# A change to a kernel

A Trainium2 kernel in Tile. Each change is traced through the code before it is run; then its result is given, and at the end why.

## The inputs

From the reference program:

~~~python
D_MODEL = 2048
BATCH = 1
SEQ = 256
DEPTH = 2
N_A = DEPTH // 2
N_B = DEPTH - N_A
MEM_LEN = 256
RET_HEADS = 8
RET_DK = D_MODEL // 16
RET_DV = 2 * RET_DK
RET_CHUNK = 128
RET_THETA_BASE = 10000.0
DIL_CONFIG = ((128, 1), (512, 4), (2048, 16))
DIL_HEADS = 16
DIL_DH = D_MODEL // 16
DIL_BLOCK = 128
MEM_HEADS = 4
MEM_DH = D_MODEL // 8
EPS = 1e-6
RET_QK_W = RET_HEADS * RET_DK
RET_V_W = RET_HEADS * RET_DV
DIL_W = DIL_HEADS * DIL_DH
MEM_W = MEM_HEADS * MEM_DH
MIX_W_A = RET_V_W + MEM_W
MIX_W_B = DIL_W + MEM_W
IN_W_A = 2 * RET_QK_W + 2 * RET_V_W + 2 * MEM_W
IN_W_B = len(DIL_CONFIG) * DIL_W + DIL_W + 2 * MEM_W
KV_W = 2 * len(DIL_CONFIG) * DIL_W
kernel_name = "yoco_retention_dilated_hybrid"
_drawn_inputs = setup_inputs
def setup_inputs(seed: int = 0) -> dict:
    key = jax.random.key(seed)
    ks = jax.random.split(key, 14)
    f32 = jnp.float32
    def w(k, shape, fan_in):
        return jax.random.normal(k, shape, f32) * (fan_in ** -0.5)
    def gain(k, shape):
        return 1.0 + 0.02 * jax.random.normal(k, shape, f32)
    return {
        "x": jax.random.normal(ks[0], (BATCH, SEQ, D_MODEL), f32),
        "mem": jax.random.normal(ks[1], (BATCH, MEM_LEN, D_MODEL), f32),
        "norm_a": gain(ks[2], (N_A, D_MODEL)),
        "w_in_a": w(ks[3], (N_A, D_MODEL, IN_W_A), D_MODEL),
        "w_out_a": w(ks[4], (N_A, MIX_W_A, D_MODEL), MIX_W_A),
        "norm_b": gain(ks[5], (N_B, D_MODEL)),
        "w_in_b": w(ks[6], (N_B, D_MODEL, IN_W_B), D_MODEL),
        "w_out_b": w(ks[7], (N_B, MIX_W_B, D_MODEL), MIX_W_B),
        "w_mem_kv": w(ks[8], (DEPTH, D_MODEL, 2 * MEM_W), D_MODEL),
        "mem_norm_g": gain(ks[9], (D_MODEL,)),
        "kv_norm_g": gain(ks[10], (D_MODEL,)),
        "w_kv": w(ks[11], (D_MODEL, KV_W), D_MODEL),
        "final_norm_g": gain(ks[12], (D_MODEL,)),
    }
def setup_inputs(seed=0):
    import zlib
    import numpy as np
    out = dict(_drawn_inputs(seed))
    spreads = {}
    factors = {'norm_a': 3.069, 'norm_b': 8.0, 'mem_norm_g': 8.0, 'kv_norm_g': 8.0, 'final_norm_g': 2.906}
    for name, (base, spread) in spreads.items():
        noise = np.random.default_rng([zlib.crc32(name.encode()), seed]).standard_normal(out[name].shape)
        drawn = base * np.exp(spread * noise) if base else spread * noise
        out[name] = __import__('jax').numpy.asarray(drawn.astype(out[name].dtype))
    for name, factor in factors.items():
        out[name] = (out[name] * factor).astype(out[name].dtype)
    return out
~~~

## The kernel

This version passes the check below. Lines that stand in the diff are not repeated here, as marked.

~~~python
from collections import deque
from contextlib import ExitStack
import concourse.bass as bass
import concourse.tile as tile
from concourse import mybir
from concourse._compat import with_exitstack
from concourse.masks import make_identity
F32 = mybir.dt.float32
F32R = mybir.dt.float32r
AF = mybir.ActivationFunctionType
ALU = mybir.AluOpType
AX = mybir.AxisListType
P = 128
D = 2048
S = 256
KT = D // P
# ... lines 17 to 31 stand in the diff
    nc = tc.nc
    pe, act, dve, pool, sp = nc.tensor, nc.scalar, nc.vector, nc.gpsimd, nc.sync
# ... lines 34 to 48 stand in the diff
        return flat(t).rearrange("p (t c) -> p t c", t=2)
    def half(t, i):
        return flat(t)[:, i * 512:(i + 1) * 512]
    def two(ps):
        return ps.rearrange("p (a b) -> p a b", a=2)
    def twice(b):
        return b.unsqueeze(1).to_broadcast([P, 2, S])
    def bank():
        return att.tile([P, 512], F32, name="att")
    def split(hi, lo, src):
        act.copy(hi, src)
        dve.tensor_tensor(lo, src, hi.bitcast(F32), ALU.subtract)
    def mm3(o, ah, al, bh, bl, first, last):
        pe.matmul(o, lhsT=ah, rhs=bh, start=first, stop=False, skip_group_check=True)
        pe.matmul(o, lhsT=ah, rhs=bl, start=False, stop=False, skip_group_check=True)
        pe.matmul(o, lhsT=al, rhs=bh, start=False, stop=last, skip_group_check=True)
    pending = deque()
    def step():
        while pending:
            try:
                next(pending[0])
                return
            except StopIteration:
                pending.popleft()
    def drain():
        while pending:
            step()
    gain = const.tile([P, 4, KT], F32, name="gain")
    GA, GB, GM, GK = range(4)
    act.dma_start(out=gain[:, GM, :], in_=g_mem)
    warm = small.tile([P, 2], F32, name="warm", bufs=1)
    dve.memset(warm, 0.0)
    act.activation(warm, warm, AF.Tanh)
    ones = const.tile([P, P], F32, name="ones")
    dve.memset(ones, 1.0)
    warm_ps = bank()
    for _ in range(10):
        pe.matmul(warm_ps[:, 0:P], lhsT=ones, rhs=ones, start=True, stop=True)
    ident = const.tile([P, P], F32, name="ident")
    make_identity(nc, ident)
    mhalf = const.tile([P, 2], F32, name="mhalf")
    dve.memset(mhalf, -0.5)
    for i, g in ((GA, g_a), (GB, g_b), (GK, g_kv)):
        pool.dma_start(out=gain[:, i, :], in_=g)
    rope_t = const.tile([P, 2, S], F32, name="rope_t")
    pool.dma_start(out=rope_t, in_=rope)
    mask_t = const.tile([P, 2, 512], F32, name="mask_t")
    pool.dma_start(out=mask_t, in_=mask)
    class Norm:
        def __init__(self, name):
            self.name = name
            self.n = 0
        def add(self, src):
            for i in range(src.shape[-1] // 512):
                sq = tmp.tile([P, 512], F32, name="sm")
                act.activation(sq, src[:, i * 512:(i + 1) * 512], AF.Square)
                for a in range(2):
                    sv = sq[:, a * S:(a + 1) * S]
                    if self.n == 0:
                        self.sq = const.tile([P, S], F32, name="sqsum")
                        dve.tensor_copy(self.sq, sv)
                    else:
                        dve.tensor_tensor(self.sq, self.sq, sv, ALU.add)
                    self.n += 1
                yield
        def finish(self):
            ps = bank()
            for t in range(2):
                pe.matmul(ps[:, t:t + 1], lhsT=self.sq[:, t * P:(t + 1) * P], rhs=ones[:, 0:1],
                          start=(t == 0), stop=(t == 1), skip_group_check=True)
            self.rstd(ps[:, 0:2])
            self.spread()
        def rstd(self, ss):
            self.r = const.tile([P, 2], F32, name=f"r_{self.name}")
            dve.tensor_scalar(self.r, ss, 1.0 / D, EPS, ALU.mult, ALU.add)
            pool.tensor_tensor(self.r, self.r, mhalf, ALU.pow)
        def spread(self):
            ps = bank()
            for t in range(2):
                dg = tmp.tile([P, 512], F32, name="p")[:, 0:P]
                dve.tensor_scalar(dg, ident, self.r[:, t:t + 1], None, ALU.mult)
                pe.matmul(ps[:, t * P:(t + 1) * P], lhsT=ones, rhs=dg, start=(t == 0), stop=(t == 1), skip_group_check=True)
            self.b = const.tile([P, S], F32, name="nb", bufs=2)
            act.copy(self.b, ps[:, 0:S])
        def factors(self):
            nm = self.name
            self.bh = const.tile([P, S], F32, name="nbh")
            dve.tensor_scalar(self.bh, self.b, 0.5, None, ALU.mult)
            for f, v in (("hr", 0.5), ("sc", 1.0 / 16.0), ("nsc", -1.0 / 16.0), ("nsd", -ISQ)):
                o = const.tile([P, 2], F32, name=f"{f}_{nm}")
                dve.tensor_scalar(o, self.r, v, None, ALU.mult)
                setattr(self, f, o)
    class SplitCols:
        def __init__(self, src, g):
            self.src, self.g, self.raw, self.parts = src, g, {}, {}
        def load(self, i):
            if i not in self.raw:
                self.raw[i] = big_tile()
                sp.dma_start(out=self.raw[i], in_=self.src[:, i])
            return self.raw[i]
# ... lines 149 to 159 stand in the diff
            for _ in self.halves(i):
                pass
            return self.parts[i]
    class SplitMix:
        def __init__(self):
            self.m, self.parts = {}, {}
        def tile(self, j):
            self.m[j] = big_tile()
# ... lines 168 to 259 stand in the diff
        return h, l
    def rows_scaled(ps, r):
        o = rows(big_tile())
        for t in range(2):
            act.activation(o[:, t, :], ps[t], AF.Copy, scale=r[:, t:t + 1])
        return o
    def rows_scaled2(ps, r):
        h, l = big_pair()
        h, l = rows(h), rows(l)
        for t in range(2):
            act.activation(h[:, t, :], ps[t], AF.Copy, scale=r[:, t:t + 1])
            dve.scalar_tensor_tensor(l[:, t, :], ps[t], r[:, t:t + 1], h[:, t, :].bitcast(F32), ALU.mult, ALU.subtract)
        return h, l
    def gate_rows(ps, hr):
        o = rows(big_tile())
        for t in range(2):
# ... lines 276 to 294 stand in the diff
            dve.tensor_tensor(b[0:64], s_[64:128], twice(sinr)[64:128], ALU.mult)
# ... lines 296 to 301 stand in the diff
        ps_p = {}
        def scores(t):
            ts = slice(t * P, (t + 1) * P)
            ps = bank()
            for hd in range(2):
                for dt in range(2):
                    i = 2 * hd + dt
                    mm3(ps[:, hd * S:(hd + 1) * S], q[0][:, i, ts], q[1][:, i, ts], k[0][:, i, :], k[1][:, i, :], i == 0, i == 3)
            mx = small.tile([P, 2], F32, name="mx")
            dve.reduce_max(mx, two(ps), AX.X)
            nm = small.tile([P, 2], F32, name="nm")
            dve.tensor_scalar(nm, mx, nrm.nsc[:, t:t + 1], None, ALU.mult)
            p = tmp.tile([P, 512], F32, name="p")
            ls = small.tile([P, 2], F32, name="ls")
            for hd in range(2):
                act.activation(p[:, hd * S:(hd + 1) * S], ps[:, hd * S:(hd + 1) * S], AF.Exp,
                               bias=nm[:, hd:hd + 1], scale=nrm.sc[:, t:t + 1], accum_out=ls[:, hd:hd + 1])
            rl = small.tile([P, 2], F32, name="rl")
            dve.reciprocal(rl, ls)
            for hd in range(2):
                hs = slice(hd * S, (hd + 1) * S)
                dve.tensor_scalar(p[:, hs], p[:, hs], rl[:, hd:hd + 1], None, ALU.mult)
            ps_p[t] = p
        def turn(t):
            pt = bank()
            for i in range(4):
                pe.transpose(pt[:, i * P:(i + 1) * P], ps_p[t][:, i * P:(i + 1) * P], ident)
            pv = pt.rearrange("p (a b) -> p a b", a=4)
            ts = slice(t * P, (t + 1) * P)
            split(ph[:, :, ts], pl[:, :, ts], pv)
        def mixed(hd):
            po = bank()
            for dt in range(2):
                cs = slice(hd * S + dt * P, hd * S + (dt + 1) * P)
                for mt in range(2):
                    mm3(po[:, dt * S:(dt + 1) * S], v[0][:, mt, cs], v[1][:, mt, cs], ph[:, 2 * hd + mt, :], pl[:, 2 * hd + mt, :],
                        dt == 0 and mt == 0, dt == 1 and mt == 1)
            dve.tensor_tensor(half(m, hd), po, half(gt, hd), ALU.mult)
        scores(0)
        yield
        scores(1)
        yield
        yield
        turn(0)
        yield
        turn(1)
        yield
        yield
        mixed(0)
        yield
        mixed(1)
        yield
    def retention(h0, u, q, k, v, gt, hr, m):
        sd, mx = {}, {}
        def scores(i):
            dc = tmp.tile([P, 512], F32, name="sm")
            sp.dma_start(out=dc, in_=decay[h0 + i])
            ps = bank()
            for kt in range(2):
                ks = slice(kt * P, (kt + 1) * P)
                mm3(ps[:, kt * S:(kt + 1) * S], k[0][:, u + i, ks], k[1][:, u + i, ks], q[0][:, u + i, :], q[1][:, u + i, :], kt == 0, kt == 1)
            s = tmp.tile([P, 512], F32, name="p")
            dve.tensor_tensor(s, ps, dc, ALU.mult)
            sh = tmp.tile([P, 2, S], F32R, name="ph")
            sl = tmp.tile([P, 2, S], F32R, name="pl")
            split(flat(sh), flat(sl), s)
            sd[i] = (sh, sl)
        def values(i):
            sh, sl = sd[i]
            es = slice(i * S, (i + 1) * S)
            po = bank()
            for t in range(2):
                ts = slice(t * P, (t + 1) * P)
                for kt in range(2):
                    mm3(po[:, t * S:(t + 1) * S], sh[:, kt, ts], sl[:, kt, ts], v[0][:, kt, es], v[1][:, kt, es],
                        t == 0 and kt == 0, t == 1 and kt == 1)
            sq = small.tile([P, 2], F32, name="sq")
            junk = tmp.tile([P, 512], F32, name="sm")
            for t in range(2):
                act.activation(junk[:, t * S:(t + 1) * S], po[:, t * S:(t + 1) * S], AF.Square, accum_out=sq[:, t:t + 1])
            cf = small.tile([P, 2], F32, name="cf")
            dve.tensor_scalar(cf, sq, 1.0 / 256.0, EPS, ALU.mult, ALU.add)
            pool.tensor_tensor(cf, cf, mhalf[:, 0:2], ALU.pow)
            dve.tensor_tensor(cf, cf, hr, ALU.mult)
            mx[i] = tmp.tile([P, 512], F32, name="p12")
            for t in range(2):
                dve.scalar_tensor_tensor(mx[i][:, t * S:(t + 1) * S], po[:, t * S:(t + 1) * S], cf[:, t:t + 1], gt[:, t, es],
                                         ALU.mult, ALU.mult)
        def turn(i):
            ps = bank()
            for dt in range(2):
                for t in range(2):
                    pe.transpose(ps[:, dt * S + t * P:dt * S + (t + 1) * P], mx[i][:, t * S + dt * P:t * S + (dt + 1) * P], ident)
            act.copy(half(m, i), ps)
        scores(0)
        yield
        scores(1)
        yield
        yield
        values(0)
        yield
        values(1)
        yield
        yield
        turn(0)
        yield
        turn(1)
        yield
    def dilated(q, k, v, gt, nsd, m):
        ps_p, pt_ = {}, {}
        def scores(hd, t):
            ts = slice(t * P, (t + 1) * P)
            ps = bank()
            mm3(ps[:, 0:S], q[0][0][:, hd, ts], q[0][1][:, hd, ts], k[0][0][:, hd, :], k[0][1][:, hd, :], True, False)
            for i in (1, 2):
                pe.matmul(ps[:, P + i * P:2 * P + i * P], lhsT=q[i][:, hd, ts], rhs=k[i][:, hd, ts],
                          start=False, stop=(i == 2), skip_group_check=True)
            sm = tmp.tile([P, 512], F32, name="sm")
            mn = small.tile([P, 1], F32, name="mn")
            dve.tensor_tensor_reduce(out=sm, in0=ps, in1=mask_t[:, t, :], scale=nsd[:, t:t + 1], scalar=3.0e38,
                                     op0=ALU.add, op1=ALU.min, accum_out=mn)
            p = tmp.tile([P, 512], F32, name="p")
            ls = small.tile([P, 1], F32, name="ls1")
            act.activation(p, sm, AF.Exp, bias=mn, scale=-1.0, accum_out=ls)
            rl = small.tile([P, 1], F32, name="rl1")
            dve.reciprocal(rl, ls)
            dve.tensor_scalar(p, p, rl, None, ALU.mult)
            ps_p[hd, t] = p
        def turn(hd, t):
            ts = slice(t * P, (t + 1) * P)
            if t == 0:
                pt_[hd] = (tmp.tile([P, 2, S], F32R, name="ph"), tmp.tile([P, 2, S], F32R, name="pl"),
                           tmp.tile([P, 2, S], F32, name="p12"))
            ph, pl, p12 = pt_[hd]
            pt = bank()
            for i in range(4):
                pe.transpose(pt[:, i * P:(i + 1) * P], ps_p[hd, t][:, i * P:(i + 1) * P], ident)
            pv = pt.rearrange("p (a b) -> p a b", a=4)
            split(ph[:, :, ts], pl[:, :, ts], pv[:, 0:2, :])
            act.copy(p12[:, :, ts], pv[:, 2:4, :])
        def mixed(hd):
            hs = slice(hd * P, (hd + 1) * P)
            ph, pl, p12 = pt_[hd]
            po = bank()[:, 0:S]
            for kt in range(2):
                mm3(po, v[0][0][:, kt, hs], v[0][1][:, kt, hs], ph[:, kt, :], pl[:, kt, :], kt == 0, False)
            for i in (1, 2):
                for t in range(2):
                    ts = slice(t * P, (t + 1) * P)
                    pe.matmul(po[:, ts], lhsT=v[i][:, t, hs], rhs=p12[:, i - 1, ts], start=False, stop=(i == 2 and t == 1),
                              skip_group_check=True)
            dve.tensor_tensor(m[:, hd, :], po, gt[:, hd, :], ALU.mult)
        units = [(hd, t) for hd in range(4) for t in range(2)]
        for n in range(len(units) + 4):
            if n < len(units):
                scores(*units[n])
                yield
            if 0 <= n - 1 < len(units):
                hd, t = units[n - 1]
                turn(hd, t)
                yield
# ... lines 463 to 496 stand in the diff
            yield from n_x.add(flat(xs.raw[i]))
        n_x.finish()
        yield
        n_x.factors()
        dve.tensor_tensor(cosr, cosr, n_x.b, ALU.mult)
        dve.tensor_tensor(sinr, sinr, n_x.b, ALU.mult)
        yield
        for i in range(4):
# ... lines 505 to 541 stand in the diff
    part = const.tile([P, 2, 4], F32, name="part")
    ORDER = (4, 5, 0, 1, 2, 3)
    for c in range(4):
        xr = rows(big_tile())
        sp.dma_start(out=xr, in_=x[:, :, c * 512:(c + 1) * 512])
        ps = dense(mix, w_oa, c, order=ORDER)
        for t in range(2):
            dve.tensor_tensor(xr[:, t, :], xr[:, t, :], ps[t], ALU.add)
# ... lines 550 to 557 stand in the diff
        dve.tensor_reduce(ss, part, AX.X, ALU.add)
        n_y.rstd(ss)
        yield
        n_y.spread()
        n_y.factors()
        yield
    pending.append(norm_y())
    mkb2, mvb2 = {}, {}
    def split_big_rows(o):
        h, l = big_pair()
        h, l = rows(h), rows(l)
        f = "p t c -> p (t c)"
        split(h.rearrange(f), l.rearrange(f), o.rearrange(f))
        return h, l
    def split_kv(c):
        mkb2[c] = split_big(mk_b[c])
        yield
        h, l = split_big_rows(mv_b[c])
        mvb2[c] = (h, l)
        yield
# ... lines 578 to 600 stand in the diff
        y = x1[c][:, t, :]
        dve.tensor_tensor(y, y, ps, ALU.add)
        junk = tmp.tile([P, 512], F32, name="sm")
        act.activation(junk, y, AF.Square, accum_out=part2[:, t, c:c + 1])
    def gain_chunk(c, t, gf):
        y = x1[c][:, t, :]
        dve.tensor_tensor(y, y, gf, ALU.mult)
    def finish_rows(t, gf):
        ss = small.tile([P, 1], F32, name="ss1")
        dve.tensor_reduce(ss, part2[:, t, :], AX.X, ALU.add)
        r = small.tile([P, 1], F32, name="rf")
        dve.tensor_scalar(r, ss, 1.0 / D, EPS, ALU.mult, ALU.add)
        pool.tensor_tensor(r, r, mhalf[:, 0:1], ALU.pow)
        gain_chunk(3, t, gf)
        for c in range(4):
            y = x1[c][:, t, :]
            if c % 2:
                act.activation(y, y, AF.Copy, scale=r)
            else:
                dve.tensor_scalar(y, y, r, None, ALU.mult)
            sp.dma_start(out=out[:, t, c * 512:(c + 1) * 512], in_=y)
    for c in range(4):
        gf = tmp.tile([P, 512], F32, name="p12")
        sp.dma_start(out=gf, in_=g_f[0:1, c * 512:(c + 1) * 512].broadcast_to([P, 512]))
        if c < 3:
            ps = dense(mix, w_ob, c, order=ORDER)
            for t in range(2):
                finish_chunk(c, t, ps[t])
                gain_chunk(c, t, gf)
        else:
            def first_half(ps0):
                finish_chunk(3, 0, ps0)
                finish_rows(0, gf)
            ps = dense(mix, w_ob, c, order=ORDER, both=12, after=first_half)
            finish_chunk(3, 1, ps[1])
            finish_rows(1, gf)
def _perm(np):
    t = np.arange(S)
    p = (t % 4) * 64 + ((t // 4) % 4) * 16 + t // 16
    order = np.empty(S, np.int64)
    order[p] = t
    return order
def _tables(np):
    f = np.float32
    t = _perm(np)
    inv = (f(1.0) / (f(10000.0) ** np.linspace(0.0, 1.0, 64, dtype=f))).astype(f)
    ang = t.astype(f)[:, None] * inv[None, :]
    c, s = np.cos(ang).T.astype(f), np.sin(ang).T.astype(f)
    rope = np.empty((P, 2, S), f)
    rope[:64, 0], rope[64:, 0] = c, c
    rope[:64, 1], rope[64:, 1] = s, -s
    rel = t[None, :] - t[:, None]
    lg = np.log1p(-(f(2.0) ** (f(-5.0) - np.arange(8, dtype=f)))).astype(np.float64)
    dec = np.where(rel >= 0, np.exp(np.maximum(rel, 0)[None] * lg[:, None, None]), 0.0) * 128.0 ** -0.5
    decay = dec.astype(f).reshape(8, 2, P, S).transpose(0, 2, 1, 3)
    d = t[:, None] - t[None, :]
    ok = [(d >= 0) & (d <= 128)] + [(d >= 0) & (d % n == 0) for n in (4, 16)]
    mask = np.empty((P, 2, 512), f)
    for tt in range(2):
        r = slice(tt * P, (tt + 1) * P)
        mask[:, tt, 0:256] = np.where(ok[0][r], 0.0, -1e30)
# ... lines 662 to 678 stand in the diff
        return a.T.reshape(4, 4, P, S).transpose(2, 0, 1, 3)
    def col_gain(g):
        return np.asarray(g).reshape(KT, P).T
    xp, mp = np.asarray(x)[0][order], np.asarray(mem)[0]
# ... lines 683 to 694 stand in the diff
        arrays[f"in_{name}_dram"] = a
        args.append(nc.dram_tensor(f"in_{name}_dram", a.shape, mybir.dt.from_np(a.dtype), kind="ExternalInput").ap())
    args.append(nc.dram_tensor("out_0_dram", (P, 2, D), F32, kind="ExternalOutput").ap())
    with tile.TileContext(nc) as tc:
        yoco_trunk_kernel(tc, *args)
    r = run_bass_kernel_spmd(nc, [arrays], core_ids=[0])
    got = r.results[0]["out_0_dram"].transpose(1, 0, 2).reshape(S, D)
    res = np.empty_like(got)
    res[order] = got
    return res[None]
~~~

## The check

Each version is built for the chip and then run in the instruction-level simulator with its race detector on. The run must end, and the outputs must be finite and agree with the reference within bounds. A version can fail by a data race, a semaphore race, a deadlock, NaN or inf, wrong values, a read of memory that it has not written, or a refusal by the build. The simulator fills memory that was never written with NaN and refuses most reads of bytes that still belong to an earlier tile. Tile gives a tile its slot at its first write; tiles of one tag take their slots in the order in which the code first writes them, while other ready work may be reordered; a deadlock over slots is found when the kernel is built. The race detector takes semaphore waits and drains, with what follows from them, as order. Queue order serves between TensorE's matmuls and transposes, except in the row-tile case below; on another engine it does not order a compute instruction's write after an earlier compute instruction's read, whatever the distance. It also counts as data races, when nothing orders them, two engines on one PSUM bank and 32-partition quadrant, reads included; two matmuls from different row tiles of one tiling mode into one bank and quadrant; and two Pool instructions in which different Q7 cores both read or both write the same 16 partitions, the cores being counted from each operand's start partition. A wait on an engine's compute instruction covers its earlier compute instructions. Most reads of SBUF or PSUM bytes last written under another tensor's name are refused, padding included.

## Change 1, to the kernel above

~~~diff
--- before.py
+++ after.py
@@ -17,15 +17,14 @@
 EPS = 1e-6
 ISQ = float(128.0) ** -0.5
 AHEAD = 100
-LOAD = 2
-RAW = 5
+RAW = 6
 BIG = 34
 @with_exitstack
 def yoco_trunk_kernel(
     ctx: ExitStack,
     tc: tile.TileContext,
     x, xt, memt,
-    w_a, w_oa, w_b, w_ob, w_mem, w_kv,
+    w_ac, w_ar, w_oa, w_b, w_ob, w_mk, w_mv, w_kc, w_vr,
     g_a, g_b, g_mem, g_kv, g_f,
     rope, decay, mask, out,
 ):
@@ -34,15 +33,23 @@
     const = ctx.enter_context(tc.tile_pool(name="const", bufs=1))
     big = ctx.enter_context(tc.tile_pool(name="big", bufs=BIG))
     wraw = ctx.enter_context(tc.tile_pool(name="wraw", bufs=RAW))
-    wspl = ctx.enter_context(tc.tile_pool(name="wspl", bufs=4))
+    wspl = ctx.enter_context(tc.tile_pool(name="wspl", bufs=3))
     tmp = ctx.enter_context(tc.tile_pool(name="tmp", bufs=2))
     small = ctx.enter_context(tc.tile_pool(name="small", bufs=4))
-    acc = ctx.enter_context(tc.tile_pool(name="acc", bufs=4, space=bass.MemoryType.PSUM))
+    acc = ctx.enter_context(tc.tile_pool(name="acc", bufs=2, space=bass.MemoryType.PSUM))
     att = ctx.enter_context(tc.tile_pool(name="att", bufs=4, space=bass.MemoryType.PSUM))
     def big_tile(dt=F32):
         return big.tile([P, 4, 256], dt, name="big")
     def big_pair():
         return big_tile(F32R), big_tile(F32R)
+    def cols_pair():
+        return [big.tile([P, 2, 2, S], F32R, name="big") for _ in range(2)]
+    def xh(part, a):
+        return part[a // 2][:, a % 2, 0, :]
+    def xl(part, a):
+        return part[a // 2][:, a % 2, 1, :]
+    def xhl(part, a):
+        return part[a // 2][:, a % 2].rearrange("p h s -> p (h s)")
     def flat(t):
         return t.rearrange("p a b -> p (a b)")
     def rows(t):
@@ -149,11 +156,11 @@
         def halves(self, i):
             if i not in self.parts:
                 rv = self.load(i)
-                self.parts[i] = h, l = big_pair()
+                self.parts[i] = part = cols_pair()
                 for a in range(4):
                     gs = gain[:, self.g, 4 * i + a:4 * i + a + 1]
-                    act.activation(h[:, a, :], rv[:, a, :], AF.Copy, scale=gs)
-                    dve.scalar_tensor_tensor(l[:, a, :], rv[:, a, :], gs, h[:, a, :].bitcast(F32), ALU.mult, ALU.subtract)
+                    act.activation(xh(part, a), rv[:, a, :], AF.Copy, scale=gs)
+                    dve.scalar_tensor_tensor(xl(part, a), rv[:, a, :], gs, xh(part, a).bitcast(F32), ALU.mult, ALU.subtract)
                     if a % 2:
                         yield
         def __getitem__(self, i):
@@ -168,92 +175,119 @@
             return self.m[j]
         def halves(self, j):
             if j not in self.parts:
-                self.parts[j] = h, l = big_pair()
+                self.parts[j] = part = cols_pair()
                 for i in range(2):
-                    split(half(h, i), half(l, i), half(self.m[j], i))
+                    split(part[i][:, :, 0, :], part[i][:, :, 1, :], self.m[j][:, 2 * i:2 * i + 2, :])
                     yield
         def __getitem__(self, j):
             for _ in self.halves(j):
                 pass
             return self.parts[j]
     loaded = deque()
-    def weights(w, c, j, g, keep=False):
-        res = []
-        for i in range(4):
-            if i % LOAD == 0:
-                if loaded:
-                    raw = loaded.popleft()
-                else:
-                    raw = wraw.tile([P, LOAD, 512], F32, name="raw")
-                    sp.dma_start(out=raw, in_=w[c, j, :, i:i + LOAD, :])
-            if keep:
-                kept = flat(big_tile(F32R))
-                wh, wl = kept[:, 0:512], kept[:, 512:1024]
-            else:
-                wh = wspl.tile([P, 512], F32R, name="wh")
-                wl = wspl.tile([P, 512], F32R, name="wl")
-            src = raw[:, i % LOAD, :]
-            with tc.high_priority(AHEAD):
-                if g is None:
-                    split(wh, wl, src)
-                else:
-                    gs = gain[:, g, 4 * j + i:4 * j + i + 1]
-                    act.activation(wh, src, AF.Copy, scale=gs)
-                    dve.scalar_tensor_tensor(wl, src, gs, wh.bitcast(F32), ALU.mult, ALU.subtract)
-            res.append((wh, wl))
-        return res
-    def dense(xs, w, c, g=None, transposed=False, order=(0, 1, 2, 3), both=None, after=None):
-        ps = [acc.tile([P, 512], F32, name="acc") for _ in range(2)]
+    def split_weights(src, g, k0, n, wh, wl):
+        with tc.high_priority(AHEAD):
+            if g is None:
+                split(wh, wl, src)
+                return
+            w = src.shape[-1] // n
+            for i in range(n):
+                cs = slice(i * w, (i + 1) * w)
+                gs = gain[:, g, k0 + i:k0 + i + 1]
+                act.activation(wh[:, cs], src[:, cs], AF.Copy, scale=gs)
+                dve.scalar_tensor_tensor(wl[:, cs], src[:, cs], gs, wh[:, cs].bitcast(F32), ALU.mult, ALU.subtract)
+    def weights(src, g, k0, n, keep=False):
+        fresh = not loaded
+        if fresh:
+            raw = wraw.tile([P, 1024], F32, name="raw")
+            sp.dma_start(out=raw, in_=src)
+        else:
+            raw = loaded.popleft()
+        if keep:
+            wh, wl = flat(big_tile(F32R)), flat(big_tile(F32R))
+        else:
+            wh = wspl.tile([P, 1024], F32R, name="wh")
+            wl = wspl.tile([P, 1024], F32R, name="wl")
+        w = 1024 // n
+        if fresh:
+            split_weights(raw, g, k0, n, wh, wl)
+        else:
+            for i in range(n):
+                cs = slice(i * w, (i + 1) * w)
+                split_weights(raw[:, cs], g, k0 + i, 1, wh[:, cs], wl[:, cs])
+        return [(wh[:, i * w:(i + 1) * w], wl[:, i * w:(i + 1) * w]) for i in range(n)]
+    def dense_cols(xs, w, c, evict, g=None):
+        for i in range(2):
+            ps = acc.tile([P, 2, 2, S], F32, name="acc")
+            for j in range(4):
+                part = xs[j]
+                for a, (wh, wl) in enumerate(weights(w[c, i, j], g, 4 * j, 4)):
+                    first, last = j == 0 and a == 0, j == 3 and a == 3
+                    for ct in range(2):
+                        cs = slice(ct * P, (ct + 1) * P)
+                        pe.matmul(ps[:, ct].rearrange("p h s -> p (h s)"), lhsT=wh[:, cs], rhs=xhl(part, a),
+                                  start=first, stop=False, skip_group_check=True)
+                        pe.matmul(ps[:, ct, 0, :], lhsT=wl[:, cs], rhs=xh(part, a),
+                                  start=False, stop=last, skip_group_check=True)
+                    if a % 2:
+                        step()
+            evict(i, ps)
+    def dense(xs, w, c, g=None, order=(0, 1, 2, 3), both=None, after=None):
+        pt = acc.tile([P, 2, 512], F32, name="acc")
+        ps = [pt[:, t, :] for t in range(2)]
         n = 4 * len(order)
         k = 0
         late = []
-        def row_part(t, hi, lo, a, wh, wl, first, last):
+        def row_part(t, part, a, wh, wl, first, last):
             ts = slice(t * P, (t + 1) * P)
-            pe.matmul(ps[t], lhsT=hi[:, a, ts], rhs=wh, start=first, stop=False)
-            pe.matmul(ps[t], lhsT=hi[:, a, ts], rhs=wl, start=False, stop=False)
-            pe.matmul(ps[t], lhsT=lo[:, a, ts], rhs=wh, start=False, stop=last)
+            pe.matmul(ps[t], lhsT=xh(part, a)[:, ts], rhs=wh, start=first, stop=False)
+            pe.matmul(ps[t], lhsT=xh(part, a)[:, ts], rhs=wl, start=False, stop=False)
+            pe.matmul(ps[t], lhsT=xl(part, a)[:, ts], rhs=wh, start=False, stop=last)
         for j in order:
             if len(order) > 4 and j == order[-1]:
                 drain()
-            hi, lo = xs[j]
-            keep = both is not None and k >= both
-            for a, (wh, wl) in enumerate(weights(w, c, j, g, keep)):
-                first, last = k == 0, k == n - 1
-                k += 1
-                if transposed:
-                    for ct in range(4):
-                        o = ps[ct // 2][:, (ct % 2) * S:(ct % 2 + 1) * S]
-                        cs = slice(ct * P, (ct + 1) * P)
-                        mm3(o, wh[:, cs], wl[:, cs], hi[:, a, :], lo[:, a, :], first and ct % 2 == 0, last and ct % 2 == 1)
-                else:
-                    row_part(0, hi, lo, a, wh, wl, first, last)
+            part = xs[j]
+            for u in range(2):
+                keep = both is not None and k >= both
+                for a, (wh, wl) in enumerate(weights(w[c, j, u], g, 4 * j + 2 * u, 2, keep), 2 * u):
+                    first, last = k == 0, k == n - 1
+                    k += 1
+                    row_part(0, part, a, wh, wl, first, last)
                     if keep:
-                        late.append((1, hi, lo, a, wh, wl, first, last))
+                        late.append((1, part, a, wh, wl, first, last))
                     else:
-                        row_part(1, hi, lo, a, wh, wl, first, last)
-                step()
-                if len(order) > 4 and k % 2 == 0:
+                        row_part(1, part, a, wh, wl, first, last)
                     step()
+                    if len(order) > 4 and k % 2 == 0:
+                        step()
         if after is not None:
             after(ps[0])
         for args in late:
             row_part(*args)
         return ps
-    def cols_plain(ps):
+    def fold(out, ps):
+        dve.tensor_tensor(two(out), ps[:, :, 0, :], ps[:, :, 1, :], ALU.add)
+    def cols_plain(*job):
         o = big_tile()
-        for i in range(2):
-            act.copy(half(o, i), ps[i])
+        dense_cols(*job[:3], lambda i, ps: fold(half(o, i), ps), *job[3:])
         return o
-    def cols_plain2(ps):
+    def cols_plain2(*job):
         h, l = big_pair()
-        for i in range(2):
-            split(half(h, i), half(l, i), ps[i])
+        def evict(i, ps):
+            s_ = tmp.tile([P, 512], F32, name="sm")
+            fold(s_, ps)
+            split(half(h, i), half(l, i), s_)
+        dense_cols(*job[:3], evict, *job[3:])
         return h, l
-    def cols_scaled(ps, b):
+    def cols_scaled(b, *job):
         o = big_tile()
-        for i in range(2):
-            dve.tensor_tensor(two(half(o, i)), two(ps[i]), twice(b), ALU.mult)
+        def evict(i, ps):
+            fold(half(o, i), ps)
+            if b is not None:
+                scale_half(o, i, b)
+        dense_cols(*job[:3], evict, *job[3:])
         return o
+    def scale_half(o, i, b):
+        dve.tensor_tensor(two(half(o, i)), two(half(o, i)), twice(b), ALU.mult)
     def split_big(o):
         h, l = big_pair()
         split(flat(h), flat(l), flat(o))
@@ -276,19 +310,23 @@
             act.activation(o[:, t, :], ps[t], AF.Tanh, scale=hr[:, t:t + 1])
             dve.scalar_tensor_tensor(o[:, t, :], o[:, t, :], 1.0, ps[t], ALU.add, ALU.mult)
         return o
-    def gate_cols(ps, bh):
+    def gate_cols(bh, *job):
         o = big_tile()
-        for i in range(2):
+        def evict(i, ps):
             hv = half(o, i)
-            dve.tensor_tensor(two(hv), two(ps[i]), twice(bh), ALU.mult)
+            fold(hv, ps)
+            dve.tensor_tensor(two(hv), two(hv), twice(bh), ALU.mult)
             th = tmp.tile([P, 512], F32, name="sm")
             act.activation(th, hv, AF.Tanh)
             dve.scalar_tensor_tensor(hv, th, 1.0, hv, ALU.add, ALU.mult)
+        dense_cols(*job[:3], evict, *job[3:])
         return o
-    def rotary(ps, cosr, sinr):
+    def rotary(cosr, sinr, *job):
         h, l = big_pair()
-        for i in range(2):
-            s_ = two(ps[i])
+        def evict(i, ps):
+            z = tmp.tile([P, 512], F32, name="p12")
+            fold(z, ps)
+            s_ = two(z)
             a = tmp.tile([P, 2, S], F32, name="p")
             b = tmp.tile([P, 2, S], F32, name="sm")
             dve.tensor_tensor(a, s_, twice(cosr), ALU.mult)
@@ -296,6 +334,7 @@
             dve.tensor_tensor(b[64:128], s_[0:64], twice(sinr)[0:64], ALU.mult)
             dve.tensor_tensor(flat(a), flat(a), flat(b), ALU.add)
             split(half(h, i), half(l, i), flat(a))
+        dense_cols(*job[:3], evict, *job[3:])
         return h, l
     def mem_attention(q, k, v, gt, nrm, m):
         ph, pl = big_pair()
@@ -463,34 +502,37 @@
             if n >= 3 and n % 2 == 1 and (n - 3) // 2 < 4:
                 mixed((n - 3) // 2)
                 yield
-    def turn_cols(xr, h, l):
+    def turn_cols(xr, part):
         for i in range(2):
             ps = bank()
             for ct in range(2):
                 for t in range(2):
                     cs = slice((2 * i + ct) * P, (2 * i + ct + 1) * P)
                     pe.transpose(ps[:, ct * S + t * P:ct * S + (t + 1) * P], xr[:, t, cs], ident)
-            split(half(h, i), half(l, i), ps)
+            split(part[i][:, :, 0, :], part[i][:, :, 1, :], two(ps))
             yield
     n_m, n_x = Norm("m"), Norm("x")
     ms = SplitCols(memt, GM)
     xs = SplitCols(xt, GA)
     ms.raw[0] = big_tile()
-    for n in range(8):
-        j, i = divmod(n, 4)
-        if n < 4:
-            sp.dma_start(out=ms.raw[0][:, i, :], in_=memt[:, 0, i, :])
-        elif n == 4:
-            ms.load(1)
-        if i % LOAD == 0:
-            loaded.append(wraw.tile([P, LOAD, 512], F32, name="raw"))
-        sp.dma_start(out=loaded[-1][:, i % LOAD, :], in_=w_mem[0, 0, j, :, i, :])
+    for j in range(4):
+        loaded.append(wraw.tile([P, 1024], F32, name="raw"))
+        if j == 0:
+            for i in range(4):
+                sp.dma_start(out=ms.raw[0][:, i, :], in_=memt[:, 0, i, :])
+                sp.dma_start(out=loaded[0][:, i * S:(i + 1) * S], in_=w_mk[0, 0, 0, 0, :, i * S:(i + 1) * S])
+        else:
+            ms.load(j)
+            sp.dma_start(out=loaded[j], in_=w_mk[0, 0, 0, j])
     def stats_m():
         for i in range(4):
             yield from n_m.add(flat(ms.raw[i]))
         n_m.finish()
         yield
-        mk_a.append(split_big(cols_scaled(ps, n_m.b)))
+        for i in range(2):
+            scale_half(mk0, i, n_m.b)
+            yield
+        mk_a.append(split_big(mk0))
         yield
     def stats_x():
         for i in range(4):
@@ -505,37 +547,38 @@
             yield from xs.halves(i)
     mk_a = []
     cosr, sinr = rope_t[:, 0, :], rope_t[:, 1, :]
-    ps = dense(ms, w_mem[0], 0, transposed=True)
+    mk0 = cols_scaled(None, ms, w_mk[0], 0)
     pending.append(stats_m())
-    ps2 = dense(ms, w_mem[0], 1, transposed=True)
+    mk1 = cols_scaled(None, ms, w_mk[0], 1)
     drain()
-    mk_a.append(split_big(cols_scaled(ps2, n_m.b)))
-    mv_a = [rows_scaled2(dense(ms, w_mem[0], 2 + c), n_m.r) for c in range(2)]
-    mk_b = [cols_scaled(dense(ms, w_mem[1], 0, transposed=True), n_m.b)]
+    for i in range(2):
+        scale_half(mk1, i, n_m.b)
+    mk_a.append(split_big(mk1))
+    mv_a = [rows_scaled2(dense(ms, w_mv[0], c), n_m.r) for c in range(2)]
+    mk_b = [cols_scaled(n_m.b, ms, w_mk[1], 0)]
     def load_x():
         for i in range(4):
             xs.load(i)
             for _ in range(4):
                 yield
     pending.append(load_x())
-    mk_b.append(cols_scaled(dense(ms, w_mem[1], 1, transposed=True), n_m.b))
+    mk_b.append(cols_scaled(n_m.b, ms, w_mk[1], 1))
     pending.append(stats_x())
-    mv_b = [rows_scaled(dense(ms, w_mem[1], 2), n_m.r)]
-    mv_b.append(rows_scaled(dense(ms, w_mem[1], 3), n_m.r))
+    mv_b = [rows_scaled(dense(ms, w_mv[1], c), n_m.r) for c in range(2)]
     drain()
     mix = SplitMix()
     for c in range(2):
-        mq = cols_plain2(dense(xs, w_a, 12 + c, transposed=True))
-        gm = gate_cols(dense(xs, w_a, 14 + c, transposed=True), n_x.bh)
+        mq = cols_plain2(xs, w_ac, 4 + c)
+        gm = gate_cols(n_x.bh, xs, w_ac, 6 + c)
         pending.append(mem_attention(mq, mk_a[c], mv_a[c], gm, n_x, mix.tile(4 + c)))
         pending.append(mix.halves(4 + c))
     for hg in range(2):
-        qT = rotary(dense(xs, w_a, hg, transposed=True), cosr, sinr)
-        kT = rotary(dense(xs, w_a, 2 + hg, transposed=True), cosr, sinr)
+        qT = rotary(cosr, sinr, xs, w_ac, hg)
+        kT = rotary(cosr, sinr, xs, w_ac, 2 + hg)
         for u in range(2):
             m = 2 * hg + u
-            v = rows_scaled2(dense(xs, w_a, 4 + m), n_x.r)
-            gt = gate_rows(dense(xs, w_a, 8 + m), n_x.hr)
+            v = rows_scaled2(dense(xs, w_ar, m), n_x.r)
+            gt = gate_rows(dense(xs, w_ar, 4 + m), n_x.hr)
             pending.append(retention(2 * m, 2 * u, qT, kT, v, gt, n_x.hr, mix.tile(m)))
             pending.append(mix.halves(m))
     x1, ys = [], []
@@ -550,8 +593,8 @@
             junk = tmp.tile([P, 512], F32, name="sm")
             act.activation(junk, xr[:, t, :], AF.Square, accum_out=part[:, t, c:c + 1])
         x1.append(xr)
-        ys.append(big_pair())
-        pending.append(turn_cols(xr, *ys[c]))
+        ys.append(cols_pair())
+        pending.append(turn_cols(xr, ys[c]))
     n_y = Norm("y")
     def norm_y():
         ss = small.tile([P, 2], F32, name="ss")
@@ -578,23 +621,22 @@
     mix = SplitMix()
     for c in range(2):
         pending.append(split_kv(c))
-        mq = cols_plain2(dense(ys, w_b, 16 + c, GB, transposed=True))
+        mq = cols_plain2(ys, w_b, 16 + c, GB)
         drain()
-        gm = gate_cols(dense(ys, w_b, 18 + c, GB, transposed=True), n_y.bh)
+        gm = gate_cols(n_y.bh, ys, w_b, 18 + c, GB)
         pending.append(mem_attention(mq, mkb2[c], mvb2[c], gm, n_y, mix.tile(4 + c)))
     for hg in range(4):
         q, k, v = [], [], []
         for i in range(3):
-            ps = dense(ys, w_b, 4 * i + hg, GB, transposed=True)
-            q.append(cols_plain2(ps) if i == 0 else cols_plain(ps))
-            kk = cols_scaled(dense(ys, w_kv, 8 * i + hg, GK, transposed=True), n_y.b)
+            q.append((cols_plain2 if i == 0 else cols_plain)(ys, w_b, 4 * i + hg, GB))
+            kk = cols_scaled(n_y.b, ys, w_kc, 4 * i + hg, GK)
             k.append(split_big(kk) if i == 0 else kk)
         for i in range(3):
-            v.append((rows_scaled2 if i == 0 else rows_scaled)(dense(ys, w_kv, 8 * i + 4 + hg, GK), n_y.r))
+            v.append((rows_scaled2 if i == 0 else rows_scaled)(dense(ys, w_vr, 4 * i + hg, GK), n_y.r))
         if hg == 3:
             pending.append(mix.halves(4))
             pending.append(mix.halves(5))
-        gt = gate_cols(dense(ys, w_b, 12 + hg, GB, transposed=True), n_y.bh)
+        gt = gate_cols(n_y.bh, ys, w_b, 12 + hg, GB)
         pending.append(dilated(q, k, v, gt, n_y.nsd, mix.tile(hg)))
     part2 = const.tile([P, 2, 4], F32, name="part")
     def finish_chunk(c, t, ps):
@@ -662,17 +704,24 @@
         for i in (1, 2):
             mask[:, tt, P + i * P:2 * P + i * P] = np.where(ok[i][r, r], 0.0, -1e30)
     return rope, np.ascontiguousarray(decay), mask
-_ORDER = ["x", "xt", "memt", "w_a", "w_oa", "w_b", "w_ob", "w_mem", "w_kv",
+_ORDER = ["x", "xt", "memt", "w_ac", "w_ar", "w_oa", "w_b", "w_ob", "w_mk", "w_mv", "w_kc", "w_vr",
           "g_a", "g_b", "g_mem", "g_kv", "g_f", "rope", "decay", "mask"]
 def kernel(x, mem, norm_a, w_in_a, w_out_a, norm_b, w_in_b, w_out_b, w_mem_kv, mem_norm_g, kv_norm_g, w_kv, final_norm_g):
     import numpy as np
     import concourse.bacc as bacc
     from concourse.bass_utils import run_bass_kernel_spmd
     order = _perm(np)
-    def blocks(w):
+    def cat(w, *spans):
+        w = np.asarray(w)
+        return np.concatenate([w[:, a:b] for a, b in spans], axis=1)
+    def rblocks(w):
         w = np.asarray(w)
         k, c = w.shape
-        return w.reshape(k // 512, 4, P, c // 512, 512).transpose(3, 0, 2, 1, 4)
+        return w.reshape(k // 512, 2, 2, P, c // 512, 512).transpose(4, 0, 1, 3, 2, 5).reshape(c // 512, k // 512, 2, P, 1024)
+    def cblocks(w):
+        w = np.asarray(w)
+        k, c = w.shape
+        return w.reshape(k // 512, 4, P, c // 512, 2, S).transpose(3, 4, 0, 2, 1, 5).reshape(c // 512, 2, k // 512, P, 1024)
     def token_rows(a):
         return a.reshape(2, P, D).transpose(1, 0, 2)
     def token_cols(a):
@@ -683,12 +732,16 @@
     rope, decay, mask = _tables(np)
     data = {
         "x": token_rows(xp), "xt": token_cols(xp), "memt": token_cols(mp),
-        "w_a": blocks(w_in_a[0]), "w_oa": blocks(w_out_a[0]), "w_b": blocks(w_in_b[0]), "w_ob": blocks(w_out_b[0]),
-        "w_mem": np.stack([blocks(w_mem_kv[i]) for i in range(2)]), "w_kv": blocks(w_kv),
+        "w_ac": cblocks(cat(w_in_a[0], (0, 2048), (6144, 8192))), "w_ar": rblocks(cat(w_in_a[0], (2048, 6144))),
+        "w_oa": rblocks(w_out_a[0]), "w_b": cblocks(w_in_b[0]), "w_ob": rblocks(w_out_b[0]),
+        "w_mk": np.stack([cblocks(cat(w_mem_kv[i], (0, 1024))) for i in range(2)]),
+        "w_mv": np.stack([rblocks(cat(w_mem_kv[i], (1024, 2048))) for i in range(2)]),
+        "w_kc": cblocks(cat(w_kv, (0, 2048), (4096, 6144), (8192, 10240))),
+        "w_vr": rblocks(cat(w_kv, (2048, 4096), (6144, 8192), (10240, 12288))),
         "g_a": col_gain(norm_a[0]), "g_b": col_gain(norm_b[0]), "g_mem": col_gain(mem_norm_g), "g_kv": col_gain(kv_norm_g),
         "g_f": np.asarray(final_norm_g).reshape(1, D), "rope": rope, "decay": decay, "mask": mask,
     }
-    nc = bacc.Bacc("TRN2", target_bir_lowering=False, num_devices=1)
+    nc = bacc.Bacc("TRN2", target_bir_lowering=False, num_devices=1, dynamic_dma_scratch_size=4096)
     arrays, args = {}, []
     for name in _ORDER:
         a = np.ascontiguousarray(data[name])
~~~

### Trace

1. Hunks in order.
 - Header: `LOAD` is removed, `RAW` goes from 5 to 6, and the weight tensors are renamed.
 - Pools: `wspl` goes from 4 to 3 buffers, and `acc` from 4 one-bank tiles to 2 two-bank tiles. Helpers `cols_pair`, `xh`, `xl` and `xhl` are new.
 - `SplitCols`, `SplitMix` and `turn_cols` write hi and lo interleaved as [P, 2, 2, S].
 - `weights` fetches 1024-wide blocks. `dense_cols` replaces the transposed `dense`.
 - `fold` is new, and the `cols_*`, `gate_cols` and `rotary` helpers use it inside `evict`.
 - Startup: four `loaded` tiles, with `mk0` and `mk1` scaled later.
 - Phase B call sites, host layouts, and `dynamic_dma_scratch_size=4096`.

2. SBUF space, in bytes per partition. The `big` pool has 34 x 4096 = 139264. `wraw` has 6 x 4096 = 24576. `wspl` has 3 x 2 x 4096 = 24576. `tmp` has 5 tags x 2 x 2048 = 20480. Together these make 208896.
 Constants: 256 + 512 + 512 + 2048 + 4096 + 1024 + 2048 + 1024 = 11520, plus about 13 small tiles of 32 bytes. `small` has 12 tags x 4 x 32 plus `warm`, about 1568. The total is about 222400.
 The active size is 229376. With 4096 of scratch, 225280 remain, so about 2880 are left. The earlier sum was 12 KiB lower under a limit 12 KiB lower. It fits.

3. PSUM space. An `acc` tile [P, 2, 2, S] is 4096 bytes, two banks, and two buffers take four banks. `att` takes the other four. `ps[:, ct]` is exactly one 2 KiB bank, and `pt[:, t, :]` in `dense` is as well. The sum is eight banks.

4. Does `start` clear a live partial sum? In `dense_cols` at j=0, a=0, ct=0 the first matmul has `start=first` and covers all 512 columns of bank 0. The `wl` matmul then adds into columns 0 to 255 with `start=False`. At ct=1 the start falls in the other bank. At j=1, a=2 both flags are false. At j=3, a=3 the `wl` matmul carries `stop=last`. The Trainium skill's PSUM page says that a start clears only its own bank, so nothing is lost. Half 0 holds wh·xh + wl·xh and half 1 holds wh·xl.

5. Host layouts. `cblocks` gives (c, i, j, P, a·256), and `w[c, i, j]` with gain index `4 * j + a` agrees. `rblocks` gives (c, j, u, P, a·512), and k = 512j + 256u + 128a + p agrees with `4 * j + 2 * u` and the enumeration from `2 * u`.
 Column 6144 was block 12 and becomes block 4 of `w_ac`. Blocks 4+m and 8+m become m and 4+m of `w_ar`. In `w_kv`, block 8i+hg becomes 4i+hg of `w_kc`, and 8i+4+hg becomes 4i+hg of `w_vr`. All indices agree.

6. Preloaded weights: `loaded[j]` receives `w_mk[0, 0, 0, j]`, which is what c=0, i=0 asks for. Four tiles are popped for j = 0 to 3, and i=1 finds the queue empty. Four of six slots are held at most, so this is consistent.

7. Are the activations written before use? `turn_cols(xr, ys[3])` is pending when `mq = cols_plain2(ys, w_b, ...)` begins, and it needs two steps. Each j gives two steps, so six steps precede `ys[3]` at j=3. `mk0` is fully written before `stats_m` is queued. `n_y.bh` is taken after `drain()`. The order holds.

8. Can the new `p12` tile `z` in `rotary` deadlock with `mx[0]` and `mx[1]` of `retention`, with two buffers? For hg=1, `retention` for m=1 is pending. Its steps are scores, scores, empty, values, values, empty, turn, turn. That is eight steps, and `evict(0)` comes after the eighth. Both transposes stand in the code before `z` is written. For hg=0 the pending work is `mem_attention`, which uses no `p12`. No cycle is found.

9. `big` slots at hg=3: `x1` 4, `ys` 8, the previous q, k, v and gate 13, five mix tiles, and the new q pair 2, which is 32 of 34. The pending `dilated` has 20 yields and ends in the fourth step of the next `dense_cols`, before `kk` is written at its eighth. The kept weights are six pairs, 12 tiles, as many as before. The slots suffice.

10. `fold`: `dve.tensor_tensor(two(out), ps[:, :, 0, :], ps[:, :, 1, :], ALU.add)`. Both tensor inputs are slices of `ps`, allocated from `acc`, a PSUM pool. Is that a legal pair for VectorE? The Trainium skill's PSUM page says that a VectorE instruction may take at most one tensor input from PSUM, and that given two, the second is read as zeros with no error reported. The printed uses outside `fold`, such as `dve.tensor_tensor(half(m, hd), po, half(gt, hd), ALU.mult)`, pair PSUM with SBUF.
 First trip, `mk0` at i=0: `out` = wh·xh + wl·xh + 0, and half 1, wh·xl, is dropped. The middle trips (`rotary`, `gate_cols`) and the last (`gate_cols` for hg=3) do the same.

11. Size of the loss. `xl` is what the F32R rounding left of the activation, and the split exists to restore it. Without it every q, k, memory key and gate from `dense_cols` carries the rounding error of single F32R activations. The gains are multiplied by 8 for `norm_b`, `mem_norm_g` and `kv_norm_g`, so attention logits are large and the exponentials magnify that error. Results stay finite. Nothing else adds half 1 back, since `fold` is its only reader.

12. Remaining places. `first_half` reads bank 0 of `pt` while the late matmuls write bank 1, so there is no bank conflict. `split` in `turn_cols` has a single PSUM input per instruction. The `sm` tile in `cols_plain2` is released within the eviction, and other `sm` tiles are also short-lived.

13. Weighing. Space, slots, layouts and order hold. The one fault is the pair of PSUM inputs in `fold`, met on every schedule. By the stated behaviour it is silent, so wrong values are forecast. A build refusal of that operand pair is the next possibility, and a pass remains if the loss stays inside the bounds or the second input is read in full.

Verdict before the run: it gives wrong values (chance of passing: 30 in 100).

### Result

The version was refused by the build.

~~~text
AssertionError: tensor_tensor: in0 and in1 cannot both be in PSUM; an instruction reads at most one non-scalar input from PSUM (copy one to SBUF first)
  line 287, in cols_scaled: dense_cols(*job[:3], evict, *job[3:])
  line 233, in dense_cols: evict(i, ps)
  line 284, in evict: fold(half(o, i), ps)
  line 268, in fold: dve.tensor_tensor(two(out), ps[:, :, 0, :], ps[:, :, 1, :], ALU.add)
~~~

## Trying a fix

Step 10 found this fault. The message refuses `in0` and `in1` of `tensor_tensor` in `fold`, line 268, reached from `evict` at line 284 in `cols_scaled`: they are `ps[:, :, 0, :]` and `ps[:, :, 1, :]`. A repair can bring half 1 into SBUF first; `fold` serves every caller.

~~~diff
--- before.py
+++ after.py
@@ -266,5 +266,6 @@
         return ps
     def fold(out, ps):
-        dve.tensor_tensor(two(out), ps[:, :, 0, :], ps[:, :, 1, :], ALU.add)
+        act.copy(two(out), ps[:, :, 1, :])
+        dve.tensor_tensor(two(out), two(out), ps[:, :, 0, :], ALU.add)
     def cols_plain(*job):
         o = big_tile()
~~~

Every `out` of `fold` is an F32 tile in SBUF, so the copy puts wh·xl there and the add reads only half 0 from PSUM. No tile or byte is added, and the dependency through `out` orders the two engines on the banks. The remaining risk is a fault that the refusal hid: the earlier first evictions after eight steps, the `big` slots in the last head group, or the SBUF total. The printed counts leave room for all three, so a pass is likely. Chance of passing: 83 in 100.

The patched version passed the check.

The run confirms that the copy followed by the add builds, runs and gives values within the bounds; the patched version was not run on a chip. The patch cures the fault: each instruction in `fold` now takes one tensor input from PSUM, and half 1 is added. It gives up the single-instruction eviction, since `act.copy` comes before each add. The interleaved layout and `dense_cols` stay as the change made them.

## Why change 1 failed

A VectorE instruction may take at most one tensor input from PSUM. The rule comes from the Trainium skill's PSUM page, and the build enforces it as it creates the instruction.

The kernel before the change needed no `fold`: `mm3` accumulated all three products into one range, and the evictions took one PSUM input each.

On a chip. The build refuses this version, so no program exists and nothing reaches a chip.

The trace in hindsight. Step 10 found the right line and the right operand rule. Step 13 went wrong: it took "no error reported" as a statement about the whole toolchain and put wrong values ahead of a refusal. That sentence describes execution; it does not say that the builder accepts the pair. The step named a refusal only as the next possibility, although the check lists a refusal by the build, and both operands are plainly slices of a PSUM tile at build time. A refusal is met before any value exists, so the values at the end of step 10 and the error estimate of step 11 concern a program that was never built.

Step 2 counts about 13 small constant tiles. These are 13 slots: `mhalf`, three `r_` tiles, eight from `factors`, and one that `part` and `part2` share, both being named `part`. The total is about 222400 bytes, as step 2 has it, so the space suffices, and the patched version passed with the same tiles.

To carry over. When a change adds a VectorE instruction such as `tensor_tensor`, count its tensor inputs in PSUM, whether they are slices of one tile or of different tiles; pointer scalars do not count. If there are two, expect the build to refuse the instruction before any question of values arises.
